# A change to a kernel

A Trainium2 kernel in Tile. Each change is traced through the code before it is run; then its result is given, and at the end why.

## The inputs

From the reference program:

~~~python
D_MODEL = 1024
BATCH = 1
SEQ = 256
DEPTH = 2
D_FF = 2816
DSA_HEADS = 4
DSA_HEAD_DIM = 128
IDX_HEADS = 8
IDX_DIM = 64
TOPK_MAX = 256
RWKV_HEADS = 8
RWKV_HEAD_DIM = 64
RWKV_WIDTH = RWKV_HEADS * RWKV_HEAD_DIM
DECAY_LORA = 64
AAA_LORA = 64
GATE_LORA = 128
RWKV_GN_EPS = 64e-5
DIFF_HEADS = 4
DIFF_QK_DIM = 64
DIFF_V_DIM = 2 * DIFF_QK_DIM
N_BRANCH = 3
BRANCH_WIDTH = 512
Q_BLOCK = 128
NORM_EPS = 1e-6
A_QKV = DSA_HEADS * DSA_HEAD_DIM
A_IQ = IDX_HEADS * IDX_DIM
DSA_SEGMENTS = (A_QKV, A_QKV, A_QKV, A_IQ, IDX_DIM, IDX_HEADS)
RWKV_SEGMENTS = (RWKV_WIDTH, RWKV_WIDTH, RWKV_WIDTH, DECAY_LORA, AAA_LORA, GATE_LORA)
DIFF_SEGMENTS = (DIFF_HEADS * 2 * DIFF_QK_DIM, DIFF_HEADS * 2 * DIFF_QK_DIM, DIFF_HEADS * DIFF_V_DIM)
GATE_COLS = N_BRANCH * D_MODEL
GROUP_SEGMENTS = (sum(DSA_SEGMENTS), sum(RWKV_SEGMENTS), sum(DIFF_SEGMENTS), GATE_COLS)
D_IN = sum(GROUP_SEGMENTS)
RWKV_STREAM = sum(RWKV_SEGMENTS)
kernel_name = 'hybrid_dsa_rwkv7_diffattn_block'
~~~

The reference program's inputs, by name, type and shape:

~~~text
x: float32 [1, 256, 1024]
ffn1_norm_pre: float32 [2, 1024]
ffn1_norm_post: float32 [2, 1024]
ffn1_w_gate: float32 [2, 1024, 2816]
ffn1_w_up: float32 [2, 1024, 2816]
ffn1_w_down: float32 [2, 2816, 1024]
mix_norm_pre: float32 [2, 1024]
mix_norm_post: float32 [2, 1024]
w_in: float32 [2, 1024, 8520]
rwkv_mu: float32 [2, 1792]
rwkv_w0: float32 [2, 512]
rwkv_w_up: float32 [2, 64, 512]
rwkv_a0: float32 [2, 512]
rwkv_a_up: float32 [2, 64, 512]
rwkv_g_up: float32 [2, 128, 512]
rwkv_k_k: float32 [2, 512]
rwkv_k_a: float32 [2, 512]
rwkv_r_k: float32 [2, 512]
rwkv_ln_w: float32 [2, 512]
rwkv_ln_b: float32 [2, 512]
diff_lambda_q1: float32 [2, 64]
diff_lambda_k1: float32 [2, 64]
diff_lambda_q2: float32 [2, 64]
diff_lambda_k2: float32 [2, 64]
diff_subln: float32 [2, 128]
w_branch: float32 [2, 3, 512, 1024]
w_out: float32 [2, 1024, 1024]
ffn2_norm_pre: float32 [2, 1024]
ffn2_norm_post: float32 [2, 1024]
ffn2_w_gate: float32 [2, 1024, 2816]
ffn2_w_up: float32 [2, 1024, 2816]
ffn2_w_down: float32 [2, 2816, 1024]
~~~

## The kernel

This version passes the check below. Parts that the changes do not touch are left out, as marked.

~~~python
import math
from contextlib import ExitStack, contextmanager
import numpy as np
import concourse.bass as bass
from concourse import mybir
F32 = mybir.dt.float32
F32R = mybir.dt.float32r
I32 = mybir.dt.int32
AF = mybir.ActivationFunctionType
OP = mybir.AluOpType
AX = mybir.AxisListType
D = 1024
T = 256
DEPTH = 2
FF = 2816
EPS = 1e-6
RING = 4
EXTRA = 7
WARM = 13, 6
LAG = 2
SHARE = 3
GN_EPS = 64e-5
CDEC = math.exp(-0.5)
C_Q, C_K, C_V, C_QI, C_KI = 0, 512, 1024, 1536, 2048
C_RW = 2120
C_DQ, C_DK, C_DV = 3912, 4424, 4936
C_G = 5448
NEG = -1.0e30
LOW = -3.0e38
USED = -3.4e38
class Block:
    def __init__(self, tc, ins, out, ctx):
        self.tc, self.nc, self.ins, self.out = tc, tc.nc, ins, out
        self.cst = self.pool(ctx, "cst")
        self.xp = self.pool(ctx, "xp")
        self.x = [None, None]
        self.hp = self.pool(ctx, "hp")
# ... lines 38 to 41 left out
        self.junk = self.pool(ctx, "junk", 2)
        self.sq = self.pool(ctx, "sq", 1)
        self.st = self.pool(ctx, "st", 4)
        self.dr = self.pool(ctx, "dr", 2, space=bass.MemoryType.DRAM)
        self.acc = self.pool(ctx, "acc", 3, space=bass.MemoryType.PSUM)
# ... lines 47 to 50 left out
        self.last = self.tr = self.dma = self.after_load = None
        self.first = ()
        self.consts = self.constants()
        next(self.consts)
    def pool(self, ctx, name, bufs=1, **kw):
        if "space" not in kw:
            kw["reuse_waits"] = "tile"
        return ctx.enter_context(self.tc.tile_pool(name=name, bufs=bufs, **kw))
    def pn(self):
        return self.tc.high_priority(offset=6000000)
    def p0(self):
        return self.tc.high_priority(offset=4000000)
    def pe(self):
        return self.tc.high_priority(offset=3000000)
    def p1(self):
        return self.tc.high_priority(offset=2000000)
    @contextmanager
    def behind(self, *ins):
        with ExitStack() as c:
            for i in ins:
                if i is not None:
                    c.enter_context(self.tc.issue_after(i.ins))
            yield
    def bank(self, pool, name="ps"):
        return pool.tile([128, 512], F32, name=name, tag="b")
    def wide(self):
        self.turn += 1
        return self.bank((self.acc, self.rwp)[self.turn % 2])
    def constants(self):
        nc, c = self.nc, self.cst
        def t(shape, name, dt=F32):
            return c.tile(shape, dt, name=name)
        jz = self.gbp.tile([128, D], F32, name="jf", tag="gb")
# ... lines 84 to 88 left out
        def cmp(name, op):
            m = t([128, 128], name)
            nc.vector.tensor_scalar(m, jf, 0.0, None, op0=op)
            return m
        with self.pn():
            self.ident = cmp("ident", OP.is_equal)
        self.one = t([128, 1], "one")
# ... lines 96 to 103 left out
        def blk(d, m):
            nc.gpsimd.memset(m, 1.0)
            v = m.rearrange("p (b c) -> p b c", c=d)
            nb = 128 // d
            nc.gpsimd.affine_select(out=v, in_=v, compare_op=OP.is_ge, fill=0.0, base=0,
                                    pattern=[[-d, nb], [0, d]], channel_multiplier=1)
            nc.gpsimd.affine_select(out=v, in_=v, compare_op=OP.is_ge, fill=0.0, base=d - 1,
                                    pattern=[[d, nb], [0, d]], channel_multiplier=-1)
            return m
# ... lines 113 to 122 left out
        ind4 = self.gbp.tile([128, D], F32, name="ind", tag="gb")[:4, :256].rearrange("p (j x) -> p j x", j=2)
# ... lines 124 to 132 left out
        def causal(name, keep, fill):
            m = t([128, 256], name)
            nc.gpsimd.memset(m, keep)
            nc.gpsimd.affine_select(out=m[:, 128:256], in_=m[:, 128:256], compare_op=OP.is_ge, fill=fill, base=0,
                                    pattern=[[-1, 128]], channel_multiplier=1)
            return m
        self.cmS = causal("cmS", 0.0, LOW)
    def keep_warm(self, n):
        with self.pn(), self.behind(self.tr):
            ps = self.bank(self.acc)
            for _ in range(n):
                self.nc.tensor.matmul(ps, self.zero[:, :128], self.zero, start=True, stop=True)
    def tick(self):
        for job in list(self.jobs):
            with self.p1(), self.behind(self.last):
                if next(job, job) is job:
                    self.jobs.remove(job)
    def drain(self, *jobs):
        while any(j in self.jobs for j in jobs):
            self.tick()
    def start(self, job):
        self.jobs.append(job)
        return job
    def load(self, src, k, n):
        raw = self.rawp.tile([128, 2048], F32, name="raw", tag="raw")
        r = raw[:, :k * n].rearrange("p (k n) -> p k n", n=n)
        with self.p0():
            cut = k if self.dma is not None else k // 2
            for a, b in ((0, cut), (cut, k)):
                if a < b:
                    self.dma = self.nc.sync.dma_start(r[:, a:b], src[a * 128:b * 128].rearrange("(k p) n -> p k n", p=128))
        if self.after_load is not None:
            f, self.after_load = self.after_load, None
            with self.behind(self.dma):
                f()
        return r
    def split(self, src, k, n, pool=None):
        pool = pool or self.ring
        hi = pool.tile([128, 1024], F32R, name="wh", tag="wh")[:, :k * n].rearrange("p (k n) -> p k n", n=n)
        lo = pool.tile([128, 1024], F32R, name="wl", tag="wl")[:, :k * n].rearrange("p (k n) -> p k n", n=n)
        with self.p0(), self.behind(*(self.first if self.last is None else ())):
            self.splits += 1
            pair = self.split_to(hi, lo, src, self.nc.gpsimd if self.share and self.splits % self.share == 0 else None)
        if self.last is None:
            self.first = pair
        return hi, lo
    def split_to(self, hi, lo, src, engine=None):
        return self.nc.scalar.copy(hi, src), (engine or self.nc.vector).tensor_sub(lo, src, hi.bitcast(F32))
    def mm3(self, ps, xh, xl, wh, wl, first, last, weights_stationary):
        mm = self.nc.tensor.matmul
        if weights_stationary:
            mm(ps, wh, xl, start=first, stop=False)
            mm(ps, wh, xh, start=False, stop=False)
            self.last = mm(ps, wl, xh, start=False, stop=last)
        else:
            mm(ps, xl, wh, start=first, stop=False)
            mm(ps, xh, wh, start=False, stop=False)
            self.last = mm(ps, xh, wl, start=False, stop=last)
    def run_skew(self, steps, head=0, tail=0):
        n = len(steps)
# ... lines 193 to 195 left out
        held = {}
        for j, (t, i) in enumerate(order):
            if self.later and (head and j == head - 1 or tail and j == len(order) - 1):
                self.later.pop(0)()
            if t == 0:
                wait = RING <= i < head or i >= n - tail
                held[i] = steps[i][0](self.extra if wait else self.ring)
            steps[i][1](t, held[i])
            self.tick()
    def steps_b(self, rows, n, ksteps, xk, psum, done=None):
        per = max(1, min(1024 // n, ksteps))
        steps, ps, raws = [], {}, {}
        nb = (n + 511) // 512
        def mk(k0):
            def ld(pool):
                if k0 % (2 * per) == 0:
                    kk = min(2 * per, ksteps - k0)
                    raws[0] = self.load(rows(k0, kk), kk, n)
                o = k0 % (2 * per)
                return self.split(raws[0][:, o:o + per, :], per, n, pool)
            def go(t, w):
                if k0 == 0:
                    ps[t] = [psum() for _ in range(nb)]
                for kk in range(per):
                    xh, xl = xk(k0 + kk, t)
                    for b in range(nb):
                        c0, c1 = b * 512, min(n, b * 512 + 512)
                        self.mm3(ps[t][b][:, :c1 - c0], xh, xl, w[0][:, kk, c0:c1], w[1][:, kk, c0:c1],
                                 k0 + kk == 0, k0 + kk == ksteps - 1, False)
                if k0 + per == ksteps and done is not None:
                    done(t, ps[t])
            return ld, go
        for k0 in range(0, ksteps, per):
            steps.append(mk(k0))
        return steps
    def load_a(self, w, c0, n):
        return self.load(w[:, c0:c0 + n], 8, n)
    def gemm_a(self, raw, n, ps):
        for j in range((n + 127) // 128):
            m = min(128, n - j * 128)
            wh, wl = self.split(raw[:, :, j * 128:j * 128 + m], 8, m)
            for k in range(8):
                self.mm3(ps[:m, j * 256:(j + 1) * 256], self.hh[:, k, :], self.hl[:, k, :],
                         wh[:, k, :], wl[:, k, :], k == 0, k == 7, True)
                if k % 8 == 7:
                    self.tick()
    def bcast(self, row, n, pool, tag, name):
        g = pool.tile([128, n], F32, name=name, tag=tag)
        with self.p0(), self.behind(self.dma):
            self.nc.sync.dma_start(g, bass.AP(tensor=row.tensor, offset=row.offset, ap=[[0, 128], [1, n]]))
        return g
    def rstd(self, parts, width):
        nc = self.nc
        ss = self.st.tile([128, 2], F32, name="ss")
        s = 1.0 / math.sqrt(width)
        for i, p in enumerate(parts):
            j = self.sq.tile([128, 512], mybir.dt.bfloat16, name="junk")
            nc.scalar.activation(j, p, AF.Square, scale=s, accum_out=ss[:, i:i + 1])
        r = self.st.tile([128, 1], F32, name="rstd")
        nc.vector.tensor_scalar(r, ss[:, 0:1], ss[:, 1:2], EPS, op0=OP.add, op1=OP.add)
        nc.gpsimd.tensor_tensor(r, r, self.mhalf[:, 0:1], op=OP.pow)
        return r
    def pre_norm(self, t):
# ... lines 259 to 261 left out
        if t == 0:
            ph, l = self.phases[0]
            self.gpre = self.bcast(self.ins[f"{ph}_norm_pre"][l], D, self.gbp, "gb", "gpre")
            self.new_h()
        else:
            self.phases.pop(0)
        g, xns = self.gpre, []
        with self.pn():
            xs = [self.x[t][:, h * 512:(h + 1) * 512] for h in range(2)]
            r = self.rstd(xs, D)
            for h in range(2):
                xn = self.junk.tile([128, 512], F32, name="xn")
                nc.vector.scalar_tensor_tensor(xn, xs[h], r, g[:, h * 512:(h + 1) * 512], op0=OP.mult, op1=OP.mult)
                xns.append(xn)
        def rest():
            with self.pn(), self.behind(self.last):
                for h in range(2):
                    ps = self.bank(self.atp).rearrange("p (k c) -> p k c", c=128)
                    for k in range(4):
                        self.tr = nc.tensor.transpose(ps[:, k, :], xns[h][:, k * 128:(k + 1) * 128], self.ident)
                    sl = (slice(None), slice(h * 4, h * 4 + 4), slice(t * 128, t * 128 + 128))
                    pair = self.split_to(self.hh[sl], self.hl[sl], ps)
                if self.last is None:
                    self.first = pair
        if self.last is None:
            rest()
        else:
            self.later.append(rest)
    def new_h(self):
        self.hh = self.hp.tile([128, 8, T], F32R, name="hh")
        self.hl = self.hp.tile([128, 8, T], F32R, name="hl")
    def hx(self, k, t):
        s = slice(t * 128, t * 128 + 128)
        return self.hh[:, k, s], self.hl[:, k, s]
    def post_norm(self, t, ps, g, factor):
        nc = self.nc
        with self.pn():
            r = self.rstd(ps, D)
            for h in range(2):
                s = slice(h * 512, h * 512 + 512)
                y = self.junk.tile([128, 512], F32, name="xn")
                nc.vector.scalar_tensor_tensor(y, ps[h], r, g[:, s], op0=OP.mult, op1=OP.mult)
                nc.vector.scalar_tensor_tensor(self.x[t][:, s], y, factor, self.x[t][:, s], op0=OP.mult, op1=OP.add)
                if not self.phases:
                    nc.sync.dma_start(self.out[0, t * 128:t * 128 + 128, s], self.x[t][:, s])
        self.pre_norm(t)
    def ffn(self, l, p, ctx):
        nc, ins = self.nc, self.ins
        wg, wu, wd = (ins[f"{p}_w_{n}"][l] for n in ("gate", "up", "down"))
        self.extra = self.pool(ctx, "extra", EXTRA)
        gp = self.pool(ctx, "gp")
        gh = [gp.tile([128, 2, T], F32R, name=f"gh{i}") for i in range(11)]
        gl = [gp.tile([128, 2, T], F32R, name=f"gl{i}") for i in range(11)]
        gate = {}
        def gate_done(t, ps):
            gate[t] = ps[0]
        def up_done(t, ps):
            with self.p1():
                a = self.junk.tile([128, 512], F32, name="xn")
                nc.scalar.activation(a, gate[t], AF.Silu)
                nc.vector.tensor_mul(a, a, ps[0])
                tr = self.bank(self.atp).rearrange("p (k c) -> p k c", c=128)
                for k in range(4):
                    nc.tensor.transpose(tr[:, k, :], a[:, k * 128:(k + 1) * 128], self.ident)
                for q in range(2):
                    s = slice(t * 128, t * 128 + 128)
                    self.split_to(gh[q][:, :, s], gl[q][:, :, s], tr[:, 2 * q:2 * q + 2, :])
        def rows(w):
            return lambda k0, k: w[k0 * 128:(k0 + k) * 128, 0:512]
        acc = self.wide
        self.run_skew(self.steps_b(rows(wg), 512, 8, self.hx, acc, gate_done)
                      + self.steps_b(rows(wu), 512, 8, self.hx, acc, up_done), head=8 if self.last is not None else 4)
        for b in range(2, 11):
            rg = self.load_a(wg, b * 256, 256)
            ru = self.load_a(wu, b * 256, 256)
            pg, pu = acc(), acc()
            self.gemm_a(rg, 256, pg)
            self.gemm_a(ru, 256, pu)
            with self.p1():
                a = self.junk.tile([128, 512], F32, name="xn")
                nc.scalar.activation(a, pg, AF.Silu)
                nc.vector.tensor_mul(a, a, pu)
                self.split_to(gh[b], gl[b], a.rearrange("p (k c) -> p k c", c=T))
        gpost = self.bcast(ins[f"{p}_norm_post"][l], D, self.gbp, "gb", "gpost")
        def gx(k, t):
            s = slice(t * 128, t * 128 + 128)
            return gh[k // 2][:, k % 2, s], gl[k // 2][:, k % 2, s]
        self.run_skew(self.steps_b(lambda k0, k: wd[k0 * 128:(k0 + k) * 128, :], D, 22, gx, acc,
                                   lambda t, ps: self.post_norm(t, ps, gpost, 0.5)), tail=EXTRA)
    def params(self, l):
        nc, ins, prm = self.nc, self.ins, self.prm
        rows = self.ep.tile([128, 512], F32, name="prow", tag="s")[:34, :128]
        r = 0
        with self.p0(), self.behind(self.dma):
            for name, n in (("mu", 14), ("w0", 4), ("a0", 4), ("k_k", 4), ("k_a", 4), ("r_k", 4)):
                nc.sync.dma_start(rows[r:r + n, :], ins[f"rwkv_{name}"][l].rearrange("(r c) -> r c", c=128))
                r += n
            self.wau = prm.tile([128, 512], F32, name="wau")
            nc.sync.dma_start(self.wau[0:64, :], ins["rwkv_w_up"][l])
            nc.sync.dma_start(self.wau[64:128, :], ins["rwkv_a_up"][l])
            self.gup = prm.tile([128, 512], F32, name="gup")
            nc.sync.dma_start(self.gup, ins["rwkv_g_up"][l])
        self.sub = self.bcast(ins["diff_subln"][l], 128, prm, "sub", "sub")
        self.li = 0.8 - 0.6 * math.exp(-0.3 * l)
        with self.p1():
            nc.vector.tensor_scalar_mul(self.sub, self.sub, 1.0 - self.li)
        lq = self.ep.tile([128, 512], F32, name="lq", tag="s")[:, :256].rearrange("p (a c) -> p a c", c=64)
        with self.p0(), self.behind(self.dma):
            for i, n in enumerate(("q1", "k1", "q2", "k2")):
                row = ins[f"diff_lambda_{n}"][l]
                nc.sync.dma_start(lq[:, i, :], bass.AP(tensor=row.tensor, offset=row.offset, ap=[[0, 128], [1, 64]]))
        with self.p1():
            ps = self.bank(self.atp)
            nc.tensor.transpose(ps[:, :34], rows, self.ident[:34, :34])
            col = prm.tile([128, 34], F32, name="col")
# ... lines 377 to 379 left out
            self.omu = prm.tile([128, 14], F32, name="omu")
            nc.vector.tensor_scalar(self.omu, self.mu, -1.0, 1.0, op0=OP.mult, op1=OP.add)
            self.oka = prm.tile([128, 4], F32, name="oka")
            nc.vector.tensor_scalar(self.oka, self.k_a, -1.0, 1.0, op0=OP.mult, op1=OP.add)
            self.rkb = prm.tile([128, 4, 2], F32, name="rkb")
            nc.vector.tensor_tensor(self.rkb, self.bones[:, None, :].to_broadcast([128, 4, 2]),
                                    self.r_k[:, :, None].to_broadcast([128, 4, 2]), op=OP.mult)
            pr = self.ep.tile([128, 512], F32, name="lpr", tag="s")[:, :128].rearrange("p (a c) -> p a c", c=64)
            lv = lq.rearrange("p (a b) c -> p a b c", b=2)
            nc.vector.tensor_tensor(pr, lv[:, :, 0, :], lv[:, :, 1, :], op=OP.mult)
            e = prm.tile([128, 2], F32, name="lam2")
            nc.vector.tensor_reduce(e, pr, axis=AX.X, op=OP.add)
            self.lam2 = e
    def mixer(self, l, ctx):
# ... lines 394 to 397 left out
        for t in range(2):
            d = self.dr.tile([128, D], F32, name=f"xd{t}")
            nc.sync.dma_start(d, self.x[t])
            xd.append(d)
        acc = lambda: self.bank(self.acc)
        va, vd = (self.xp.tile([128, 2, 512], F32, name=n, tag=tag) for n, tag in (("va", "x0"), ("vd", "x1")))
        def rows(c0):
            return lambda k0, k: w[k0 * 128:(k0 + k) * 128, c0:c0 + 512]
        def keep(dst):
            def f(t, ps):
                with self.pe():
                    nc.scalar.copy(dst[:, t, :], ps[0])
            return f
        wb = ins["w_branch"][l]
        gates, mx, kept = {}, {}, {}
        def gate(n, t, h):
            if n != 1 and (n, h) != (0, 0):
                return self.ep.tile([128, 512], F32, name="g", tag="s")
            key, o = (n, t if n == 1 else 0), h if n == 1 else t
            if not o:
                kept[key] = (self.tp.tile([128, 1024], F32, name="g1", tag="qk", bufs=4) if n == 1 else
                             self.xp.tile([128, 1024], F32, name="g0", tag="x0"))
            return kept[key][:, o * 512:o * 512 + 512]
        def gate_steps(n, h, acc=acc):
            def gate_done(t, ps):
                with self.pe():
                    gates[n, t, h] = gate(n, t, h)
                    nc.scalar.copy(gates[n, t, h], ps[0])
            return self.steps_b(rows(C_G + n * D + h * 512), 512, 8, self.hx, acc, gate_done)
        self.ep = self.pool(ctx, "ep", 10, side="right")
        with ExitStack() as c0:
            self.extra = self.pool(c0, "extra", 3)
            self.run_skew(self.steps_b(rows(C_V), 512, 8, self.hx, self.wide, keep(va))
                          + gate_steps(2, 0, self.wide), head=8)
        self.yp = self.pool(ctx, "yp")
        self.y2 = self.pool(ctx, "y2")
        c2 = ExitStack()
        c2.__enter__()
        self.tp = self.pool(c2, "tp", 2)
        c1 = ExitStack()
        c1.__enter__()
        self.rs = self.pool(c1, "rs", 2, side="right")
        self.lp = self.pool(c1, "lp", 12, side="right")
        self.arp = self.pool(c1, "arp", 4, side="right")
        self.params(l)
        def cols(c0, tag):
            d = self.tp.tile([128, 4, T], F32, name=tag, tag="qk", bufs=4)
            for b in range(2):
                raw = self.load_a(w, c0 + b * 256, 256)
                ps = acc()
                self.gemm_a(raw, 256, ps)
                with self.pe():
                    nc.scalar.copy(d[:, 2 * b:2 * b + 2, :], ps.rearrange("p (j c) -> p j c", c=T))
            return d
        self.gp = None
        st = {}
        self.share = SHARE
        st["qi"] = cols(C_QI, "qi")
        raw = self.load_a(w, C_KI, 72)
        ps = acc()
        self.gemm_a(raw, 72, ps)
        with self.pe():
            st["kw"] = self.tp.tile([128, 512], F32, name="kw", tag="rl", bufs=1)[:72, :T]
            nc.scalar.copy(st["kw"], ps[:72, :T])
        dsa = self.start(self.dsa(st, va))
        rwkv = self.rwkv_in(w, l, st)
        st["q"] = cols(C_Q, "q")
        st["k"] = cols(C_K, "k")
        self.run_skew(self.steps_b(rows(C_DV), 512, 8, self.hx, acc, keep(vd)))
        st["dq"] = cols(C_DQ, "dq")
        while "scored" not in st:
            self.tick()
        st["dk"] = cols(C_DK, "dk")
        diff = self.start(self.diff(st, vd))
        for n, h in ((1, 0), (1, 1), (0, 0), (0, 1), (2, 1)):
            self.run_skew(gate_steps(n, h))
        self.share = 0
        self.drain(rwkv)
        c1.__exit__(None, None, None)
        self.gp = self.pool(ctx, "gp", side="right")
        def pieces(y):
            return lambda k, t: tuple(p[k // 2][:, k % 2, t * 128:t * 128 + 128] for p in y)
        yb = self.new_y(self.gp)
        with self.p1():
            for i in range(2):
                self.split_to(yb[0][i], yb[1][i], st["yb"][:, 2 * i:2 * i + 2, :])
        def proj_steps(n, y, prev=None, last=False, acc=acc):
            def proj_done(h):
                def f(t, ps):
                    with self.p1():
                        g = gates[n, t, h]
                        nc.vector.tensor_mul(g, g, ps[0])
                        if prev is not None:
                            nc.vector.tensor_add(g, g, gates[prev, t, h])
                        if last:
                            tr = self.bank(self.atp).rearrange("p (k c) -> p k c", c=128)
                            for k in range(4):
                                nc.tensor.transpose(tr[:, k, :], g[:, k * 128:(k + 1) * 128], self.ident)
                            mx[t, h] = [self.ep.tile([128, 4, 128], F32R, name=n, tag="s") for n in ("mh", "ml")]
                            self.split_to(*mx[t, h], tr)
                return f
            out = []
            for h in range(2):
                src = lambda k0, k, h=h: wb[n, k0 * 128:(k0 + k) * 128, h * 512:h * 512 + 512]
                out += self.steps_b(src, 512, 4, pieces(y), acc, proj_done(h))
            return out
        self.drain(dsa, diff)
        with self.p1(), self.behind(self.exp):
            for g in gates.values():
                nc.scalar.activation(g, g, AF.Sigmoid)
        self.run_skew(proj_steps(1, yb))
        self.run_skew(proj_steps(0, st["ya"], prev=1))
        for t in range(2):
            self.x[t] = self.xp.tile([128, D], F32, name=f"xr{t}", tag=f"x{t}")
            nc.sync.dma_start(self.x[t], xd[t])
        gpost = self.bcast(ins["mix_norm_post"][l], D, self.gbp, "gb", "gpost")
        c2.__exit__(None, None, None)
        self.extra = self.pool(ctx, "extra", EXTRA)
        steps = proj_steps(2, st["yc"], prev=0, last=True, acc=self.wide)
        wo = ins["w_out"][l]
        steps += self.steps_b(lambda k0, k: wo[k0 * 128:(k0 + k) * 128, :], D, 8,
                              lambda k, t: tuple(p[:, k % 4, :] for p in mx[t, k // 4]), self.wide,
                              lambda t, ps: self.post_norm(t, ps, gpost, 1.0))
        self.run_skew(steps, tail=EXTRA)
    def new_y(self, pool):
        return [[pool.tile([128, 2, T], F32R, name=n, tag="y", bufs=8 if pool is self.gp else 4) for _ in range(2)]
                for n in ("yh", "yl")]
    def softmax(self, lm, n, S, name):
        nc = self.nc
        nm = self.st.tile([128, 4], F32, name="nm" + name)
        sm = self.st.tile([128, 4], F32, name="sm" + name)
        nc.vector.tensor_reduce(nm[:, :n], lm, axis=AX.X, op=OP.max, negate=True)
        for i in range(n):
            self.exp = nc.scalar.activation(lm[:, i, :], lm[:, i, :], AF.Exp, bias=nm[:, i:i + 1], accum_out=sm[:, i:i + 1])
        nc.vector.reciprocal(sm[:, :n], sm[:, :n])
        return sm
    def dsa(self, st, va):
        nc = self.nc
        qi, kw = st["qi"], st["kw"]
        ki = self.tp.tile([128, T], F32, name="ki", bufs=1)
        ps = self.bank(self.atp)
        nc.tensor.matmul(ps[:, :T], self.id2, kw[0:64, :], start=True, stop=True)
        nc.scalar.copy(ki, ps[:, :T])
        wi = self.tp.tile([128, 2, 8], F32, name="wi", bufs=1)
        ps = self.bank(self.atp)
        for t in range(2):
            nc.tensor.transpose(ps[:, t * 8:t * 8 + 8], kw[64:72, t * 128:t * 128 + 128], self.ident[64:72, 64:72])
        nc.scalar.mul(wi, ps[:, :16].rearrange("p (t h) -> p t h", h=8), 8 ** -0.5)
        sel = []
        for t in range(2):
            S = 128 * (t + 1)
            o = 256 - S
            ts = slice(t * 128, t * 128 + 128)
            sc = self.tp.tile([128, S], F32, name="sc", tag="sc", bufs=2)
            for b in range(4):
                yield
                ps = self.bank(self.atp)[:, :2 * S].rearrange("p (j s) -> p j s", s=S)
                rw = slice(b % 2 * 64, b % 2 * 64 + 64)
                heads = [2 * (b // 2 * 2 + j) + b % 2 for j in range(2)]
                for j in range(2):
                    nc.tensor.matmul(ps[:, j, :], qi[rw, heads[j] // 2, ts], ki[rw, :S], start=True, stop=True)
                rl = self.tp.tile([128, 512], F32, name="rl", tag="rl", bufs=1)[:, :2 * S].rearrange("p (j s) -> p j s", s=S)
                nc.scalar.activation(rl, ps, AF.Relu, scale=0.125)
                for j in range(2):
                    src = self.cmS[:, o:] if b == 0 and j == 0 else sc
                    nc.vector.scalar_tensor_tensor(sc, rl[:, j, :], wi[:, t, heads[j]:heads[j] + 1], src,
                                                   op0=OP.mult, op1=OP.add)
            for _ in range(8):
                m8 = self.st.tile([128, 8], F32, name="m8")
# ... lines 567 to 570 left out
            sel.append(sc)
        st["scored"] = True
        while "k" not in st:
            yield
        q, k = st["q"], st["k"]
        pt0 = self.tp.tile([128, 4, T], F32, name="pt0", tag="pt0", bufs=1)
        pt1 = self.tp.tile([128, 4, 128], F32, name="pt1", tag="pt1", bufs=1)
        for t in range(2):
            S = 128 * (t + 1)
            ts = slice(t * 128, t * 128 + 128)
            lm = self.tp.tile([128, 1024], F32, name="lm", tag="lm", bufs=1)[:, :4 * S].rearrange("p (j s) -> p j s", s=S)
            for h2 in range(2):
                yield
                ps = self.bank(self.atp)[:, :2 * S].rearrange("p (j s) -> p j s", s=S)
                for j in range(2):
                    nc.tensor.matmul(ps[:, j, :], q[:, 2 * h2 + j, ts], k[:, 2 * h2 + j, :S], start=True, stop=True)
                nc.vector.scalar_tensor_tensor(lm[:, 2 * h2:2 * h2 + 2, :], ps, 128 ** -0.5,
                                               sel[t][:, None, :].to_broadcast([128, 2, S]), op0=OP.mult, op1=OP.add)
            rs = self.softmax(lm, 4, S, "a")
            for h in range(4):
# ... lines 591 to 593 left out
            for s in range(t + 1):
                yield
                ps = self.bank(self.atp).rearrange("p (h c) -> p h c", c=128)
                for h in range(4):
                    nc.tensor.transpose(ps[:, h, :], lm[:, h, s * 128:s * 128 + 128], self.ident)
                nc.scalar.copy(pt0[:, :, ts] if s == 0 else pt1, ps)
        y = st["ya"] = self.new_y(self.y2)
        for h2 in range(2):
            yield
            ps = self.bank(self.atp).rearrange("p (j c) -> p j c", c=T)
            for j in range(2):
                h = 2 * h2 + j
                hs = slice(h * 128, h * 128 + 128)
                nc.tensor.matmul(ps[:, j, :], va[:, 0, hs], pt0[:, h, :], start=True, stop=False)
                nc.tensor.matmul(ps[:, j, 128:], va[:, 1, hs], pt1[:, h, :], start=False, stop=True)
            self.split_to(y[0][h2], y[1][h2], ps)
        st["attended"] = True
    def diff(self, st, vd):
        nc = self.nc
# ... lines 613 to 619 left out
        lam = self.prm.tile([128, 1], F32, name="lam")
        nc.vector.tensor_scalar(lam, e[:, 0:1], e[:, 1:2], self.li, op0=OP.subtract, op1=OP.add)
        for t in range(2):
            S = 128 * (t + 1)
            o = 256 - S
            ts = slice(t * 128, t * 128 + 128)
            pt0 = self.tp.tile([128, 4, 128], F32, name="dpt0", tag="pt0", bufs=1)
            pt1 = self.tp.tile([128, 4, 128], F32, name="dpt1", tag="pt1", bufs=1) if t else None
            for h2 in range(2):
                lm = self.tp.tile([128, 1024], F32, name="lm", tag="lm", bufs=1)[:, :4 * S].rearrange(
                    "p (j s) -> p j s", s=S)
                for mp in range(2):
                    yield
                    ps = self.bank(self.atp)[:, :2 * S].rearrange("p (j s) -> p j s", s=S)
                    rw = slice(mp * 64, mp * 64 + 64)
                    for j in range(2):
                        h = 2 * h2 + j
                        nc.tensor.matmul(ps[:, j, :], q[rw, h, ts], k[rw, h, :S], start=True, stop=True)
                    nc.vector.scalar_tensor_tensor(lm[:, 2 * mp:2 * mp + 2, :], ps, 0.125,
                                                   self.cmS[:, None, o:].to_broadcast([128, 2, S]),
                                                   op0=OP.mult, op1=OP.add)
                rs = self.softmax(lm, 4, S, "d")
                for j in range(2):
                    p0, p1 = lm[:, j, :], lm[:, 2 + j, :]
                    nc.vector.tensor_scalar(p1, p1, rs[:, 2 + j:3 + j], lam, op0=OP.mult, op1=OP.mult)
                    nc.vector.scalar_tensor_tensor(p0, p0, rs[:, j:j + 1], p1, op0=OP.mult, op1=OP.subtract)
                for _ in range(LAG):
                    yield
                for s in range(t + 1):
                    yield
                    ps = self.bank(self.atp)[:, :256].rearrange("p (h c) -> p h c", c=128)
                    for j in range(2):
                        nc.tensor.transpose(ps[:, j, :], lm[:, j, s * 128:s * 128 + 128], self.ident)
                    nc.scalar.copy((pt1 if s else pt0)[:, 2 * h2:2 * h2 + 2, :], ps)
            yield
            ps = self.bank(self.atp).rearrange("p (h c) -> p h c", c=128)
            for h in range(4):
                hs = slice(h * 128, h * 128 + 128)
                nc.tensor.matmul(ps[:, h, :], pt0[:, h, :], vd[:, 0, hs], start=True, stop=t == 0)
                if t:
                    nc.tensor.matmul(ps[:, h, :], pt1[:, h, :], vd[:, 1, hs], start=False, stop=True)
            ss = self.st.tile([128, 4], F32, name="dss")
            for h in range(4):
                j = self.sq.tile([128, 512], mybir.dt.bfloat16, name="junk")
# ... lines 664 to 666 left out
            yt = self.junk.tile([128, 512], F32, name="yt", tag="xn").rearrange("p (h c) -> p h c", c=128)
# ... lines 668 to 673 left out
        while self.gp is None:
            yield
        y = st["yc"] = self.new_y(self.gp)
        for t, yt in enumerate(yts):
            yield
            ps = self.bank(self.atp).rearrange("p (h c) -> p h c", c=128)
            for h in range(4):
                nc.tensor.transpose(ps[:, h, :], yt[:, h, :], self.ident)
            for i in range(2):
                sl = (slice(None), slice(None), slice(t * 128, t * 128 + 128))
                self.split_to(y[0][i][sl], y[1][i][sl], ps[:, 2 * i:2 * i + 2, :])
    def rwkv_in(self, w, l, st):
        nc = self.nc
        def shifted(dst, m0):
            raw = self.load_a(w, C_RW + m0 * 128, 256)
            ps = self.bank(self.acc)
            self.gemm_a(raw, 256, ps)
            with self.pe():
                for j in range(2):
                    z, p = dst[j], ps[:, j * T:(j + 1) * T]
                    nc.scalar.mul(z, p, self.omu[:, m0 + j:m0 + j + 1])
                    nc.vector.scalar_tensor_tensor(z[:, 1:T], p[:, 0:T - 1], self.mu[:, m0 + j:m0 + j + 1], z[:, 1:T],
                                                   op0=OP.mult, op1=OP.add)
        wa = self.rs.tile([128, T], F32, name="wa", bufs=1)
        sg = self.rs.tile([128, T], F32, name="sg", bufs=1)
        shifted([wa, sg], 12)
        strip = self.rs.tile([128, 16, 16], F32, name="strip", tag="q", bufs=8)
        halves = [dict(hf=hf, sg=sg) for hf in range(2)]
        self.start(self.rwkv_lora(halves, wa, sg))
        for hf, h in enumerate(halves):
            for n, m0 in (("k", 4), ("v", 8), ("r", 0)):
                d = self.ep.tile([128, 2, T], F32, name=n, tag="s")
                shifted([d[:, 0, :], d[:, 1, :]], m0 + 2 * hf)
                h[n] = d
            if hf == 0:
                self.start(self.rwkv_pre(h, strip))
        def job():
            yield from self.rwkv_pre(halves[1], strip)
            while "ready" not in halves[0]:
                yield
            Z = yield from self.rwkv_solve(list(zip(halves[0]["up"], halves[1]["up"])), strip)
            yield from self.rwkv(halves, Z, l, st)
        return self.start(job())
    def rwkv_lora(self, halves, wa, sg):
# ... lines 718 to 720 left out
        for hf, h in enumerate(halves):
            yield
            if hf:
                pair = self.yp.tile([128, 4, T], F32, name="lora", tag="yb")
                h["sw"], h["a"] = pair[:, 0:2, :], pair[:, 2:4, :]
            else:
                for n in ("sw", "a"):
                    h[n] = self.ep.tile([128, 2, T], F32, name=n, tag="s")
            pss = [self.bank(self.rwp).rearrange("p (j c) -> p j c", c=T) for _ in range(2)]
            for j in range(2):
                pr = 2 * hf + j
                for ps, rows in zip(pss, (slice(0, 64), slice(64, 128))):
                    nc.tensor.matmul(ps[:, j, :], self.wau[rows, pr * 128:pr * 128 + 128], wa[rows, :],
                                     start=True, stop=True)
            for dst, ps, bias in ((h["sw"], pss[0], self.w0), (h["a"], pss[1], self.a0)):
                for j in range(2):
                    nc.scalar.activation(dst[:, j, :], ps[:, j, :], AF.Sigmoid, bias=bias[:, 2 * hf + j:2 * hf + j + 1])
    def rwkv_pre(self, h, strip):
        nc = self.nc
        hf, r, k, v, sw, a = (h[n] for n in ("hf", "r", "k", "v", "sw", "a"))
        E = lambda name: self.ep.tile([128, 2, T], F32, name=name, tag="s")
        vt = h["vt"] = self.rs.tile([128, 2, 256], F32, name="vt", bufs=2)
        ps = self.bank(self.rwp).rearrange("p (c j x) -> p c j x", c=2, j=2)
        for c in range(2):
            for j in range(2):
                nc.tensor.transpose(ps[:, c, j, :], v[:, j, c * 128:c * 128 + 128], self.ident)
        nc.scalar.copy(vt, ps.rearrange("p c j x -> p c (j x)"))
        kk = E("kk")
        for j in range(2):
# ... lines 750 to 752 left out
        yield
        nb = self.bank(self.rwp)
        for c in range(2):
            for j in range(2):
                nc.tensor.matmul(nb[:, c * 4 + j * 2:c * 4 + j * 2 + 2], sq[:, j, c * 128:c * 128 + 128], self.bones,
                                 start=True, stop=True)
        rn = self.st.tile([128, 8], F32, name="rn")
        nc.vector.tensor_scalar_max(rn, nb[:, :8], 1e-24)
        nc.gpsimd.tensor_tensor(rn, rn, self.mhalf, op=OP.pow)
        kp = E("kp")
        for j in range(2):
            i = 2 * hf + j
            nc.vector.tensor_scalar(kp[:, j, :], a[:, j, :], self.k_a[:, i:i + 1], self.oka[:, i:i + 1],
                                    op0=OP.mult, op1=OP.add)
        nc.vector.tensor_mul(kp, kp, k)
        rk = E("rk")
        nc.vector.tensor_mul(rk, r, kp)
        for _ in range(2 * LAG):
            yield
        nb = self.bank(self.rwp)
        for c in range(2):
            for j in range(2):
                nc.tensor.matmul(nb[:, c * 4 + j * 2:c * 4 + j * 2 + 2], rk[:, j, c * 128:c * 128 + 128],
                                 self.rkb[:, 2 * hf + j, :], start=True, stop=True)
        bn = h["bn"] = self.rs.tile([128, 8], F32, name="bn", bufs=2)
        nc.vector.tensor_copy(bn, nb[:, :8])
        ps = self.bank(self.rwp)
        for c in range(2):
            nc.tensor.transpose(ps[:4, c * 128:c * 128 + 128], rn[:, c * 4:c * 4 + 4], self.ident)
        rnT = [self.rs.tile([128, 256], F32R, name="rnT", tag="q", bufs=8)[:4] for _ in range(2)]
        self.split_to(*rnT, ps[:4, :T])
        cs = E("cs")
        for j in range(2):
            for c in range(2):
                s = slice(c * 128, c * 128 + 128)
                nc.vector.tensor_tensor_scan(cs[:, j, s], self.one.to_broadcast([128, 128]), sw[:, j, s], 0.0,
                                             op0=OP.mult, op1=OP.add)
        cm = self.rs.tile([128, 4], F32, name="cm", bufs=2)
        c4 = cs.rearrange("p j (c x) -> p (j c) x", x=128)
# ... lines 792 to 794 left out
        sp = h["sp"] = self.rs.tile([128, 2], F32, name="sp", bufs=2)
        cmv = cm.rearrange("p (j c) -> p j c", c=2)
        dsum = self.rs.tile([128, 2], F32, name="dsum", bufs=2)
        nc.vector.tensor_add(dsum, cs[:, :, 127], cmv[:, :, 1])
        yield
        ps = self.bank(self.rwp).rearrange("p (j c) -> p j c", c=T)
        for j in range(2):
            for i in range(2):
# ... lines 803 to 810 left out
        bk = self.gbp.tile([128, 2, 2, T], F32, name=f"bk{hf}", tag="gb")
        beta, kappa = h["beta"], h["kappa"] = bk[:, 0], bk[:, 1]
        nc.vector.tensor_mul(beta, a, e2)
        ar = h["ar"] = [self.arp.tile([128, 2, 2, 128], F32, name=f"ar{c}", tag="s") for c in range(2)]
# ... lines 815 to 819 left out
        h["up"] = [self.lp.tile([128, 4, 128], F32, name=f"up{i}", tag="s") for i in range(3)]
        yield
        pss = [self.bank(self.rwp).rearrange("p (u x) -> p u x", x=128) for _ in range(2)]
        for u in range(4):
            c, j = u // 2, u % 2
# ... lines 825 to 827 left out
        for b, ps in enumerate(pss):
            if b:
                yield
            L = self.lp.tile([128, 4, 128], F32, name="L", tag="s")
            nc.vector.tensor_tensor(L, ps, self.mstrict[:, None, :].to_broadcast([128, 4, 128]), op=OP.mult)
            tmp = self.lp.tile([128, 4, 128], F32, name="tmp", tag="s")
# ... lines 834 to 846 left out
    def rwkv_solve(self, Ls, strip):
        nc = self.nc
        S = lambda name: self.rs.tile([128, 16, 16], F32, name=name, tag="q", bufs=8)
        d1 = self.dr.tile([16, 128, 16], F32, name="d1")
        nc.sync.dma_start(d1.rearrange("u t c -> t u c"), strip)
        lb, X, XT, pr = S("lb"), S("X"), S("XT"), S("pr")
# ... lines 853 to 863 left out
        d2 = self.dr.tile([16, 128, 16], F32, name="d2")
        nc.sync.dma_start(d2.rearrange("u (b i) c -> (u b) i c", i=16), XT)
        zs = S("zs")
        nc.sync.dma_start(zs, d2.rearrange("u t c -> t u c"))
        d3 = self.dr.tile([1024, 16], F32, name="d3")
        nc.sync.dma_start(d3.rearrange("(b i) c -> b i c", i=16), X[0:128:2])
        xs = self.rs.tile([128, 8, 16], F32, name="xs", tag="q", bufs=8)
# ... lines 871 to 874 left out
        for q in range(4):
            Zs.append(self.ep.tile([128, 4, 128], F32, name="Z", tag="s"))
            nc.vector.tensor_tensor(Zs[q].rearrange("p u (g x) -> p u g x", x=16),
                                    zs[:, 4 * q:4 * q + 4, None, :].to_broadcast([128, 4, 8, 16]), d16, op=OP.mult)
            if q < 2:
                Ts.append(self.ep.tile([128, 4, 128], F32, name="T", tag="s"))
# ... lines 881 to 883 left out
        for i, mask in enumerate(self.lev):
# ... lines 885 to 889 left out
            for g in range(2):
                yield
                if i:
                    zc = self.ep.tile([128, 4, 128], F32, name="zc", tag="s")
# ... lines 894 to 904 left out
                W = self.lp.tile([128, 4, 128], F32, name="W", tag="s")
# ... lines 906 to 916 left out
    def rwkv(self, halves, Z, l, st):
        nc = self.nc
        L4 = lambda name: self.lp.tile([128, 512], F32, name=name, tag="s")
        Q = lambda name: self.rs.tile([128, 256], F32, name=name, tag="q", bufs=8)
# ... lines 921 to 945 left out
        for c in range(2):
# ... lines 947 to 994 left out
            for hf, h in enumerate(halves):
# ... lines 996 to 1008 left out
                mean = self.st.tile([128, 4], F32, name="mean")
# ... lines 1010 to 1015 left out
                var = self.st.tile([128, 4], F32, name="var")
# ... lines 1017 to 1031 left out
        y = st["yb"] = self.yp.tile([128, 4, T], F32, name="yb", tag="yb")
# ... lines 1033 to 1039 left out
def hybrid_block(tc, ins, out, phases=None):
    nc = tc.nc
    with ExitStack() as ctx:
        b = Block(tc, ins, out, ctx)
        x = ins["x"][0]
        phases = phases or [(p, l) for l in range(DEPTH) for p in ("ffn1", "mix", "ffn2")]
        b.phases = list(phases)
        def load_x(t):
            b.x[t] = b.xp.tile([128, D], F32, name=f"x{t}", tag=f"x{t}")
            with b.p0():
                nc.sync.dma_start(b.x[t], x[t * 128:t * 128 + 128, :])
        def second():
            with b.behind(*b.first):
                b.pre_norm(1)
            b.later.pop()()
        load_x(0)
        b.keep_warm(WARM[0])
        b.pre_norm(0)
        b.keep_warm(WARM[1])
        b.after_load = lambda: load_x(1)
        b.later.append(second)
        for ph, l in phases:
            with ExitStack() as c:
                if ph == "mix":
                    b.mixer(l, c)
                else:
                    b.ffn(l, ph, c)
_INS = ["x", "ffn1_norm_pre", "ffn1_norm_post", "ffn1_w_gate", "ffn1_w_up", "ffn1_w_down", "mix_norm_pre",
# ... lines 1068 to 1071 left out
_OUTS = [((1, T, D), "float32")]
def kernel(**inputs):
# ... lines 1074 to 1080 left out
    for name in _INS:
        a = _np.ascontiguousarray(inputs[name])
        arrays[f"in_{name}_dram"] = a
        args[name] = nc.dram_tensor(f"in_{name}_dram", a.shape, _mybir.dt.from_np(a.dtype), kind="ExternalInput").ap()
    outs = []
    for i, (shape, dtype) in enumerate(_OUTS):
        dt = _mybir.dt.from_np(_np.dtype(dtype))
        outs.append(nc.dram_tensor(f"out_{i}_dram", shape, dt, kind="ExternalOutput").ap())
# ... lines 1089 to 1093 left out
~~~

## The check

Each version is built for the chip and then run in the instruction-level simulator with its race detector on. The run must end, and the outputs must be finite and agree with the reference within bounds. A version can fail by a data race, a semaphore race, a deadlock, NaN or inf, wrong values, a read of memory that it has not written, or a refusal by the build. The simulator fills memory that was never written with NaN and refuses most reads of bytes that still belong to an earlier tile. Tile gives a tile its slot at its first write; tiles of one tag take their slots in the order in which the code first writes them, while other ready work may be reordered; a deadlock over slots is found when the kernel is built. The race detector takes semaphore waits and drains, with what follows from them, as order. Queue order serves between TensorE's matmuls and transposes, except in the row-tile case below; on another engine it does not order a compute instruction's write after an earlier compute instruction's read, whatever the distance. It also counts as data races, when nothing orders them, two engines on one PSUM bank and 32-partition quadrant, reads included; two matmuls from different row tiles of one tiling mode into one bank and quadrant; and two Pool instructions in which different Q7 cores both read or both write the same 16 partitions, the cores being counted from each operand's start partition. A wait on an engine's compute instruction covers its earlier compute instructions. Most reads of SBUF or PSUM bytes last written under another tensor's name are refused, padding included.

## Change 1, to the kernel above

~~~diff
--- before.py
+++ after.py
@@ -230,15 +230,21 @@
         return steps
     def load_a(self, w, c0, n):
         return self.load(w[:, c0:c0 + n], 8, n)
-    def gemm_a(self, raw, n, ps):
+    def gemm_a(self, raw, n, psum, out, scope):
+        mm = self.nc.tensor.matmul
         for j in range((n + 127) // 128):
             m = min(128, n - j * 128)
             wh, wl = self.split(raw[:, :, j * 128:j * 128 + m], 8, m)
+            ps = psum()[:m]
             for k in range(8):
-                self.mm3(ps[:m, j * 256:(j + 1) * 256], self.hh[:, k, :], self.hl[:, k, :],
-                         wh[:, k, :], wl[:, k, :], k == 0, k == 7, True)
-                if k % 8 == 7:
-                    self.tick()
+                two = [lambda **kw: mm(ps, wh[:, k, :], self.h[:, k].rearrange("p a c -> p (a c)"), **kw),
+                       lambda **kw: mm(ps[:, :T], wl[:, k, :], self.hh[:, k, :], **kw)]
+                for i, f in enumerate(two if k < 7 else two[::-1]):
+                    self.last = f(start=k == i == 0, stop=k == 7 and i == 1)
+            self.tick()
+            with scope():
+                d = out(j, m)
+                self.nc.vector.tensor_reduce(d, ps.rearrange("p (a c) -> p c a", a=2), axis=AX.X, op=OP.add)
     def bcast(self, row, n, pool, tag, name):
         g = pool.tile([128, n], F32, name=name, tag=tag)
         with self.p0(), self.behind(self.dma):
@@ -288,8 +294,8 @@
         else:
             self.later.append(rest)
     def new_h(self):
-        self.hh = self.hp.tile([128, 8, T], F32R, name="hh")
-        self.hl = self.hp.tile([128, 8, T], F32R, name="hl")
+        self.h = self.hp.tile([128, 8, 2, T], F32R, name="h")
+        self.hl, self.hh = self.h[:, :, 0, :], self.h[:, :, 1, :]
     def hx(self, k, t):
         s = slice(t * 128, t * 128 + 128)
         return self.hh[:, k, s], self.hl[:, k, s]
@@ -310,6 +316,7 @@
         wg, wu, wd = (ins[f"{p}_w_{n}"][l] for n in ("gate", "up", "down"))
         self.extra = self.pool(ctx, "extra", EXTRA)
         gp = self.pool(ctx, "gp")
+        up = self.pool(ctx, "up", 2)
         gh = [gp.tile([128, 2, T], F32R, name=f"gh{i}") for i in range(11)]
         gl = [gp.tile([128, 2, T], F32R, name=f"gl{i}") for i in range(11)]
         gate = {}
@@ -334,13 +341,13 @@
         for b in range(2, 11):
             rg = self.load_a(wg, b * 256, 256)
             ru = self.load_a(wu, b * 256, 256)
-            pg, pu = acc(), acc()
-            self.gemm_a(rg, 256, pg)
-            self.gemm_a(ru, 256, pu)
+            a, u = self.junk.tile([128, 512], F32, name="xn"), up.tile([128, 512], F32, name="un")
+            self.gemm_a(rg, 256, acc, lambda j, m: a[:, j * T:(j + 1) * T], self.p1)
             with self.p1():
-                a = self.junk.tile([128, 512], F32, name="xn")
-                nc.scalar.activation(a, pg, AF.Silu)
-                nc.vector.tensor_mul(a, a, pu)
+                nc.scalar.activation(a, a, AF.Silu)
+            self.gemm_a(ru, 256, acc, lambda j, m: u[:, j * T:(j + 1) * T], self.p1)
+            with self.p1():
+                nc.vector.tensor_mul(a, a, u)
                 self.split_to(gh[b], gl[b], a.rearrange("p (k c) -> p k c", c=T))
         gpost = self.bcast(ins[f"{p}_norm_post"][l], D, self.gbp, "gb", "gpost")
         def gx(k, t):
@@ -444,21 +451,15 @@
             d = self.tp.tile([128, 4, T], F32, name=tag, tag="qk", bufs=4)
             for b in range(2):
                 raw = self.load_a(w, c0 + b * 256, 256)
-                ps = acc()
-                self.gemm_a(raw, 256, ps)
-                with self.pe():
-                    nc.scalar.copy(d[:, 2 * b:2 * b + 2, :], ps.rearrange("p (j c) -> p j c", c=T))
+                self.gemm_a(raw, 256, acc, lambda j, m: d[:, 2 * b + j, :], self.pe)
             return d
         self.gp = None
         st = {}
         self.share = SHARE
         st["qi"] = cols(C_QI, "qi")
         raw = self.load_a(w, C_KI, 72)
-        ps = acc()
-        self.gemm_a(raw, 72, ps)
-        with self.pe():
-            st["kw"] = self.tp.tile([128, 512], F32, name="kw", tag="rl", bufs=1)[:72, :T]
-            nc.scalar.copy(st["kw"], ps[:72, :T])
+        st["kw"] = self.tp.tile([128, 512], F32, name="kw", tag="rl", bufs=1)[:72, :T]
+        self.gemm_a(raw, 72, acc, lambda j, m: st["kw"], self.pe)
         dsa = self.start(self.dsa(st, va))
         rwkv = self.rwkv_in(w, l, st)
         st["q"] = cols(C_Q, "q")
@@ -686,11 +687,11 @@
         nc = self.nc
         def shifted(dst, m0):
             raw = self.load_a(w, C_RW + m0 * 128, 256)
-            ps = self.bank(self.acc)
-            self.gemm_a(raw, 256, ps)
+            zs = self.junk.tile([128, 512], F32, name="xn")
+            self.gemm_a(raw, 256, lambda: self.bank(self.acc), lambda j, m: zs[:, j * T:(j + 1) * T], self.pe)
             with self.pe():
                 for j in range(2):
-                    z, p = dst[j], ps[:, j * T:(j + 1) * T]
+                    z, p = dst[j], zs[:, j * T:(j + 1) * T]
                     nc.scalar.mul(z, p, self.omu[:, m0 + j:m0 + j + 1])
                     nc.vector.scalar_tensor_tensor(z[:, 1:T], p[:, 0:T - 1], self.mu[:, m0 + j:m0 + j + 1], z[:, 1:T],
                                                    op0=OP.mult, op1=OP.add)
~~~

### Trace

1. The diff, hunk by hunk.
   - `gemm_a` takes `psum, out, scope`. It uses one bank per j, a 512-wide `wh` matmul and a 256-wide `wl` matmul per k, then a Vector `tensor_reduce` into `out(j, m)`.
   - `new_h` makes one F32R tile `h` of [128, 8, 2, 256] in `hp`; `hl` is plane 0 and `hh` is plane 1.
   - `ffn` gets a new pool `up` with 2 slots. Its block loop uses `a` (`junk`, tag `xn`) and `u` (`up`).
   - `cols` reduces directly into `d[:, 2 * b + j, :]`.
   - `kw` (tag `rl`) is named before its gemm.
   - `shifted` stages through `zs` (`junk`, tag `xn`) instead of reading PSUM.

2. The arithmetic of `gemm_a`. The moving operand `self.h[:, k].rearrange("p a c -> p (a c)")` is 2·256 = 512 contiguous elements, first `hl`, then `hh`. Columns 0–255 of the bank gather wh·hl, and columns 256–511 gather wh·hh. The second lambda adds wl·hh into `ps[:, :T]`. The reduce over `"p (a c) -> p c a"` with a=2 adds column c to column 256+c, giving wh·hl + wl·hh + wh·hh. Those are the same three products as `mm3`, and the result keeps the [m, 256] layout of features on partitions.

3. Do the accumulation flags survive different widths? `start=k == i == 0` chains to k == 0 and i == 0.
   - k=0: `wh` has start=True over all 512 columns, clears the bank's bits and sets them on all 512. `wl` has start=False and adds onto columns 0–255.
   - k=3: both add.
   - k=7: `two[::-1]` puts `wl` first with stop=False, then `wh` with stop=True over all 512 columns.

   Only one start falls in each bank and only one group is open in it, so the Trainium skill's PSUM warning about a second `first_mm` clearing a neighbour's bits has nothing to act on. The old code did start a second group in the other half of one bank after the first had finished; the new one takes a fresh bank per j.

4. Are the lambdas bound late? `k`, `ps`, `wh` and `wl` are read when `f(...)` is called, inside the same k trip. The `out` lambdas capture `b`, `d`, `a`, `u` and `zs`, and run inside the same `gemm_a` call. Each gets its current value.

5. Operand legality. Output N=512 in fp32 is 2048 bytes, one bank, and `steps_b` already streams 512 columns. With m=72, `ps` is [72, 512], the stationary is [128, 72] and `out` is `st["kw"]` of [72, 256]. The reduce runs on Vector, has one PSUM input and a fp32 SBUF output, and nothing goes to Pool. Its input view is [m, 256, 2] and its output [m, 256]; `d[:, 2 * b + j, :]` and `a[:, j * T:(j + 1) * T]` both have 256 columns. Both matmul operands are F32R tiles written as F32R by `split_to`.

6. Could a bank be read while TensorE writes it? The reduce depends on the k=7 `wh` matmul, which covers every column it reads, and the bank's next tile waits for the reduce. `self.tick()` stands between them in code order; printed jobs take `atp` and `rwp` banks, never `acc`. In `ffn`, `self.wide` also hands out `rwp`, but `drain` has finished the mixer's jobs before `ffn`. A block now takes four turns instead of two, still even, and each bank is freed by its own reduce before more than two are wanted. No bank is held across a call.

7. The merged `h`. `self.hh[sl]` has shape [128, 4, 128] inside plane 1 and `self.hl[sl]` the same in plane 0, each matching the transposed bank. `rest` for t=0 and t=1, two halves each, fills all 8 k, both planes, 256 columns. The full-width read `self.h[:, k]` first occurs in the `ffn` block loop or in `cols`, after a `run_skew` with `head=8` or 4, which has popped the pending `rest` or `second`. So all bytes are written, under the one name `h`. Interleaved planes may create extra waits, but those follow code order and by themselves cannot form a cycle. With `hp` at one slot, the next `h` is first written in a `rest` appended from `post_norm`; the steps after that read `gh`/`gl` or `mx`, not the old `h`.

8. Slots of `junk`/`xn` (2 slots). In `ffn` block b=2, `a` is first written by the j=0 reduce, survives the `ru` gemm and ends at `split_to`. Block 3 takes the other slot, and block 10 follows the same alternation; no job runs there. Earlier `xn` tiles of `pre_norm` have been read by `rest` in the head. `u` in `up` is first written after `a`'s Silu and freed by `tensor_mul`. Silu in place on `a` is ordered after both reduces and before the multiply.

9. Could `zs` starve against jobs in the mixer? `diff` holds `yt` tiles, two of tag `xn`, until `self.gp` is set. Yet `diff` starts only after `rwkv_in` has returned and after `cols(C_DK)`, so all seven or so `shifted` calls are past. While `yt` tiles occupy both slots, the rwkv job must finish first in code order, and the change adds no `junk` request there. The left-out lines of `rwkv_pre` (750–752) and `dsa` (567–570) are not visible; nothing printed holds two `xn` tiles over a tick.

10. `shifted` itself. `scalar.mul(z, p, ...)` reads `zs`, then `scalar_tensor_tensor` reads `p[:, 0:T - 1]` and `z[:, 1:T]`. Both SBUF inputs start at partition 0, so the different-quadrant hang of the Trainium skill's VectorE page is not in play. Each half of `zs` is written in full by its reduce, and column 0 of `z` comes from the mul alone as before. Reuse of `zs` waits for Scalar and Vector readers through its release.

11. `qk` and `rl` order. First writes of the `cols` tiles run qi, q, k, dq, dk; dk's write follows the `while "scored" not in st` loop, by which time `qi` is done with. The tick before the first reduce into `d` allocates no `qk`. `kw` is first written before `dsa` starts, so its place ahead of every `rl` tile holds.

12. Space. `up` adds 2·2048 = 4096 bytes. The `ffn` phase pools are `gp` 22·2048 = 45056, `extra` 7·8192 = 57344 and `up` 4096, together 106496. The mixer's last part holds `ep` 20480, `yp` 4096, `y2` 8192, `gp` 16384 and `extra` 57344, also 106496, over the same base pools. `h` is 16384 bytes, as `hh` plus `hl` were. The phase that already fits is no smaller than the new one.

13. Weighing. No fault was found in flags, layout, slots or space. The riskiest new access is the reduce over a bank whose two halves were fed by matmuls of different widths; it closes on `two[::-1]` with `stop=k == 7 and i == 1`, plus the single full-width start. The remaining doubt is unseen `junk` use in left-out job lines. The forecast is that the version builds, runs to the end and agrees with the reference.

Verdict before the run: it passes the check (chance of passing: 87 in 100).

### Result

The version passed the check. It also gave the right result on a Trainium2 chip.

## Why change 1 passed

A near version was refused by the build:

~~~text
AssertionError: tensor_tensor: in0 and in1 cannot both be in PSUM; an instruction reads at most one non-scalar input from PSUM (copy one to SBUF first)
  line 1090, in kernel: hybrid_block(tc, args, outs[0])
  line 1066, in hybrid_block: b.ffn(l, ph, c)
  line 344, in ffn: self.gemm_a(rg, 256, acc, lambda j, m: a[:, j * T:(j + 1) * T], self.p1)
  line 247, in gemm_a: self.nc.vector.tensor_tensor(d, ps[:, :T], ps[:, T:], op=OP.add)
~~~

From that version to this one:

~~~diff
--- before.py
+++ after.py
@@ -245,5 +245,5 @@
             with scope():
                 d = out(j, m)
-                self.nc.vector.tensor_tensor(d, ps[:, :T], ps[:, T:], op=OP.add)
+                self.nc.vector.tensor_reduce(d, ps.rearrange("p (a c) -> p c a", a=2), axis=AX.X, op=OP.add)
     def bcast(self, row, n, pool, tag, name):
         g = pool.tile([128, n], F32, name=name, tag=tag)
@@ -317,4 +317,5 @@
         self.extra = self.pool(ctx, "extra", EXTRA)
         gp = self.pool(ctx, "gp")
+        up = self.pool(ctx, "up", 2)
         gh = [gp.tile([128, 2, T], F32R, name=f"gh{i}") for i in range(11)]
         gl = [gp.tile([128, 2, T], F32R, name=f"gl{i}") for i in range(11)]
@@ -341,5 +342,5 @@
             rg = self.load_a(wg, b * 256, 256)
             ru = self.load_a(wu, b * 256, 256)
-            a, u = (self.junk.tile([128, 512], F32, name=n, tag=n) for n in ("xn", "un"))
+            a, u = self.junk.tile([128, 512], F32, name="xn"), up.tile([128, 512], F32, name="un")
             self.gemm_a(rg, 256, acc, lambda j, m: a[:, j * T:(j + 1) * T], self.p1)
             with self.p1():
~~~

`gemm_a` now leaves a sum in two halves of one bank: `wh` times `self.h[:, k]` gives the `hl` product in columns 0–255 and the `hh` product in 256–511, while `wl` times `self.hh` adds into `ps[:, :T]`. The halves must then be added. The line that does it legally is `self.nc.vector.tensor_reduce(d, ps.rearrange("p (a c) -> p c a", a=2), axis=AX.X, op=OP.add)`: one PSUM view, summed over a=2.

The near version added the same halves with `tensor_tensor(d, ps[:, :T], ps[:, T:], op=OP.add)`, and the build refused it because in0 and in1 were both in PSUM. The deciding rule, at most one non-scalar PSUM input per instruction, stands in that message. The Trainium skill's PSUM page has it too for VectorE, adding that a second PSUM input reads as zeros with no error. The near kernel itself was not run.

The halves are complete when read. The only start=True is the full 512-column `wh` matmul at k=0. At k=7 `two[::-1]` puts the full-width one last, with `stop=k == 7 and i == 1`. Each j takes its own bank, so no second start clears these bits.

The trace in hindsight. Steps 2, 3 and 5 decided it; step 5's "one PSUM input" is the property the near version lacked, though the trace never says that a plain add of the halves would be illegal. Step 9 is false in "nothing printed holds two `xn` tiles over a tick": `pre_norm` keeps both `xn` tiles in `xns` until a later `rest`, and `diff` yields while going through `yts`, which the same step counts as two. Its other argument holds: seven `shifted` calls (one plus six) precede `diff`. Step 9 also leaned on left-out lines of `rwkv_pre` and `dsa`; the pass settles that doubt for the build and this run. Step 12's two sums both recount to 106496.

To carry over. When a change splits one accumulated result over two regions of PSUM, check how they are combined: a VectorE instruction may take only one tensor input from PSUM, so a two-input add of both halves is out, while a reduce over one view of the bank is allowed.
